# A change to a kernel

A Trainium2 kernel in Tile. Each change is traced through the code before it is run; then its result is given, and at the end why.

## The inputs

From the reference program:

~~~python
D_MODEL = 1024
BATCH = 1
SEQ = 256
DEPTH = 4
N_MIXERS = 3
PLE_DIM = 256
D_FF = 4 * D_MODEL
EPS = 1e-6
NEG_INF = -1e30
S5_GROUP = 16
S5_GROUPS = D_MODEL // S5_GROUP
S5_STATE = 64
S5_CHUNK = 128
FOX_HEADS = 16
FOX_HEAD_DIM = D_MODEL // FOX_HEADS
FOX_IN = 3 * D_MODEL + FOX_HEADS
Q_BLOCK = 128
GLA_HEADS = 4
GLA_KD = D_MODEL // 2
GLA_VD = D_MODEL
GLA_DK = GLA_KD // GLA_HEADS
GLA_DV = GLA_VD // GLA_HEADS
GLA_RANK = 16
GLA_GATE_NORM = 16.0
GLA_CHUNK = 64
GLA_IN = 2 * GLA_KD + 2 * GLA_VD + GLA_RANK
N_A = (DEPTH + 2) // 3
N_B = (DEPTH + 1) // 3
N_C = DEPTH // 3
kernel_name = "hybrid_s5_fox_gla_trunk"
_drawn_inputs = setup_inputs
def setup_inputs(seed: int = 0) -> dict:
    key = jax.random.key(seed)
    ks = iter(jax.random.split(key, 40))
    f32 = jnp.float32
    def nrm(shape, scale):
        return jax.random.normal(next(ks), shape, f32) * scale
    def gain(shape):
        return 1.0 + nrm(shape, 0.02)
    D = D_MODEL
    inputs = {}
    inputs['x'] = nrm((BATCH, SEQ, D), 1.0)
    inputs['p'] = nrm((DEPTH, BATCH, SEQ, PLE_DIM), 1.0)
    inputs['norm_mix'] = gain((DEPTH, D))
    inputs['norm_mlp'] = gain((DEPTH, D))
    inputs['norm_ple'] = gain((DEPTH, D))
    inputs['s5_w_in'] = nrm((N_A, D, D), D ** -0.5)
    inputs['s5_lam_re'] = -0.5 + nrm((N_A, S5_GROUPS, S5_STATE), 0.01)
    inputs['s5_lam_im'] = (math.pi * jnp.arange(S5_STATE, dtype=f32))[None, None, :] + nrm((N_A, S5_GROUPS, S5_STATE), 0.01)
    inputs['s5_log_dt'] = jax.random.uniform(next(ks), (N_A, S5_GROUPS), f32, minval=math.log(1e-3), maxval=math.log(1e-1))
    inputs['s5_b_re'] = nrm((N_A, S5_GROUPS, S5_STATE, S5_GROUP), (2 * S5_GROUP) ** -0.5)
    inputs['s5_b_im'] = nrm((N_A, S5_GROUPS, S5_STATE, S5_GROUP), (2 * S5_GROUP) ** -0.5)
    inputs['s5_c_re'] = nrm((N_A, S5_GROUPS, S5_GROUP, S5_STATE), (S5_STATE) ** -0.5)
    inputs['s5_c_im'] = nrm((N_A, S5_GROUPS, S5_GROUP, S5_STATE), (S5_STATE) ** -0.5)
    inputs['s5_d'] = nrm((N_A, D), 1.0)
    inputs['s5_w_glu'] = nrm((N_A, D, 2 * D), D ** -0.5)
    inputs['s5_w_out'] = nrm((N_A, D, D), D ** -0.5)
    inputs['fox_w_in'] = nrm((N_B, D, FOX_IN), D ** -0.5)
    inputs['fox_b_f'] = jax.random.uniform(next(ks), (N_B, FOX_HEADS), f32, minval=1.0, maxval=5.0)
    inputs['fox_w_out'] = nrm((N_B, D, D), D ** -0.5)
    inputs['gla_w_in'] = nrm((N_C, D, GLA_IN), D ** -0.5)
    inputs['gla_w_g2'] = nrm((N_C, GLA_RANK, GLA_KD), GLA_RANK ** -0.5)
    inputs['gla_b_g'] = nrm((N_C, GLA_KD), 0.1)
    inputs['gla_norm'] = gain((N_C, GLA_VD))
    inputs['gla_w_out'] = nrm((N_C, GLA_VD, D), GLA_VD ** -0.5)
    inputs['mlp_w1'] = nrm((DEPTH, D, D_FF), D ** -0.5)
    inputs['mlp_w2'] = nrm((DEPTH, D_FF, D), D_FF ** -0.5)
    inputs['ple_proj'] = nrm((DEPTH, PLE_DIM, D), PLE_DIM ** -0.5)
    inputs['ple_gate'] = nrm((DEPTH, D, D), D ** -0.5)
    inputs['final_norm'] = gain((D,))
    return inputs
def setup_inputs(seed=0):
    import zlib
    import numpy as np
    out = dict(_drawn_inputs(seed))
    spreads = {}
    factors = {'norm_mix': 3.358,
     'norm_ple': 8.0,
     's5_lam_re': 8.0,
     'gla_b_g': 4.121,
     'gla_norm': 8.0,
     'final_norm': 2.745}
    for name, (base, spread) in spreads.items():
        noise = np.random.default_rng([zlib.crc32(name.encode()), seed]).standard_normal(out[name].shape)
        drawn = base * np.exp(spread * noise) if base else spread * noise
        out[name] = __import__('jax').numpy.asarray(drawn.astype(out[name].dtype))
    for name, factor in factors.items():
        out[name] = (out[name] * factor).astype(out[name].dtype)
    return out
~~~

## The kernel

This version passes the check below. Parts that the changes do not touch are left out, as marked.

~~~python
# ... lines 1 to 5 stand in the diff
from concourse.masks import make_identity
from concourse._compat import with_exitstack
F32 = mybir.dt.float32
F32R = mybir.dt.float32r
BF16 = mybir.dt.bfloat16
AF = mybir.ActivationFunctionType
ALU = mybir.AluOpType
AX = mybir.AxisListType
PSUM = bass.MemoryType.PSUM
# ... lines 15 to 25 stand in the diff
    left, parts = 2.0 * math.pi, []
    for bits in (12, 12, 24):
        m, e = math.frexp(left)
        c = math.ldexp(round(m * 2 ** bits), e - bits)
        parts.append(float(np.float32(c)))
        left -= parts[-1]
    return parts
TURN = _turn()
def drain(steps):
    while True:
        try:
            next(steps)
        except StopIteration as e:
            return e.value
class Trunk:
    def __init__(self, ctx, tc, A):
        self.tc, self.nc, self.A = tc, tc.nc, A
# ... lines 43 to 45 left out
        self.wp = pool("wp", bufs=4)
        self.sc = pool("sc", bufs=2)
        self.dram = pool("dram", bufs=1, space=bass.MemoryType.DRAM)
        self.sm = pool("sm", bufs=4)
        self.pp = pool("pp", bufs=4, space=PSUM)
        self.kept = self.ahead = self.last_unit = None
        self.lo_after = []
        self.pp_done = {}
        P = 128
        const = lambda name, shape, dt=F32: self.const.tile(shape, dt, name=name)
        self.lam = self.s5_load(0)
        self.gains = const("gains", [P, 3 * DEPTH + 1, 8])
        nc.sync.dma_start(self.gains, A["gains"])
        self.HH = [const(f"h{k}", [P, 2, T]) for k in range(4)]
        self.H = [self.HH[k // 2][:, k % 2] for k in range(8)]
        for k in range(4):
            nc.sync.dma_start(self.HH[k], A["xT"][k * 256:(k + 1) * 256, :].rearrange("(k p) t -> p k t", p=P))
        self.ident = const("ident", [P, P])
        make_identity(nc, self.ident)
        self.mhalf = const("mhalf", [P, 1])
        nc.gpsimd.memset(self.mhalf, -0.5)
        self.mean = const("mean", [P, 1])
        nc.gpsimd.memset(self.mean, 1.0 / D)
        self.ones = const("ones", [P, P])
        nc.gpsimd.memset(self.ones, 1.0)
        self.blk = const("blk", [P, 2])
# ... lines 72 to 78 stand in the diff
        nc.gpsimd.memset(self.zero, 0.0)
        self.halfpi = const("halfpi", [P, 1])
# ... lines 81 to 95 stand in the diff
    def t2(self, name, shape=(128, 512), dt=F32, tag="s2"):
        return self.sc.tile(list(shape), dt, name=name, tag=tag, bufs=BUFS[tag])
    def a2(self, name, shape=(128, 512), dt=F32):
        return self.t2(name, shape, dt, "a2")
    def g2(self, name, shape=(128, 512), dt=F32):
        return self.t2(name, shape, dt, "g2")
    def f2(self, name, shape=(128, 2, T), dt=F32):
        return self.t2(name, shape, dt, "s2")
    def t4(self, name, shape=(128, 1024), dt=F32, tag="m4"):
        return self.sc.tile(list(shape), dt, name=name, tag=tag, bufs=BUFS[tag])
    def small(self, name, shape, dt=F32, bufs=2):
        return self.sm.tile(list(shape), dt, name=name, bufs=bufs)
    def psum(self, shape=(128, 512), tag="wk"):
        return self.pp.tile(list(shape), F32, name=tag, tag=tag, bufs=BUFS[tag])
    def ktiles(self, name, n=8, tag="x4"):
        return [self.t4(name, (128, 2, 2, T), F32R, tag) for _ in range(n // 2)]
    def unit(self, src, nk, nc_, scale=None):
        nc = self.nc
        raw = self.wp.tile([128, nk, nc_], F32, name="raw", tag="raw", bufs=BUFS["raw"])
        self.last_unit = nc.sync.dma_start(raw, src.rearrange("(k p) n -> p k n", p=128))
        hi = self.wp.tile([128, nk, nc_], F32R, name="whi", tag="wh", bufs=BUFS["wh"])
        lo = self.wp.tile([128, nk, nc_], F32R, name="wlo", tag="wl", bufs=BUFS["wl"])
# ... lines 118 to 125 left out
    def units(self, w, nk, cb, scale=None):
        for k in range(0, nk, UK):
            yield k, self.unit(w[k * 128:(k + UK) * 128, cb * 512:(cb + 1) * 512], UK, 512, scale)
    def col(self, ps, x, hi, lo, first, last):
        mm = self.nc.tensor.matmul
        mm(ps, hi, x[:, 0], start=first, stop=False, skip_group_check=True)
        mm(ps, hi, x[:, 1], start=False, stop=False, skip_group_check=True)
        self.last_mm = mm(ps, lo, x[:, 0], start=False, stop=last, skip_group_check=True)
    def dense(self, x, w, evac, cbs=(0, 1), scale=None, mid=None, tags=("acc", "acc")):
        nk = 2 * len(x)
        i = 0
        for cb in cbs:
            ps = [self.psum((128, 2, T), tags[cb % 2]) for _ in range(2)]
            for k0, (hi, lo) in self.units(w, nk, cb, scale):
                self.pairs(ps, x, hi, lo, k0, k0 == 0, k0 + UK == nk)
                if mid and i in mid:
                    mid[i]()
                i += 1
            for n in range(2):
                evac(cb * 2 + n, ps[n])
    def pairs(self, ps, x, hi, lo, k, first, last):
        for n in range(4):
            s = slice(n * 128, (n + 1) * 128)
            for i in range(UK):
                self.col(ps[n // 2][:, n % 2], x[(k + i) // 2][:, (k + i) % 2], hi[:, i, s], lo[:, i, s], first and i == n % 2 == 0,
                         last and i == UK - 1)
# ... lines 152 to 160 left out
    def banks(self, tags):
        return [self.psum((128, 2, T), t) for t in tags]
# ... lines 163 to 167 left out
    def rows(self, x, w, cb, evac):
        mm = self.nc.tensor.matmul
        nk = 2 * len(x)
        ps = [self.psum(tag="acc") for _ in range(2)]
        for k0, (hi, lo) in self.units(w, nk, cb):
            for half in range(2):
                t = slice(half * 128, (half + 1) * 128)
                for k in range(UK):
                    a = x[(k0 + k) // 2][:, (k0 + k) % 2]
                    mm(ps[half], a[:, 0, t], hi[:, k], start=k0 + k == 0, stop=False)
                    mm(ps[half], a[:, 0, t], lo[:, k], start=False, stop=False)
# ... lines 179 to 206 stand in the diff
    def split_T(self, src, dst, half, tag="wk"):
        ps = self.psum((128, 4, 128), tag)
        for j in range(4):
            self.nc.tensor.transpose(ps[:, j, :], src[:, j * 128:(j + 1) * 128], self.ident)
        t = slice(half * 128, (half + 1) * 128)
        for j in range(2):
            self.split(ps[:, 2 * j:2 * j + 2], dst[j][:, :, 0, t], dst[j][:, :, 1, t])
# ... lines 214 to 218 left out
    def out_proj(self, x, w):
        def evac(n, ps):
            self.nc.vector.tensor_tensor(self.HH[n], self.HH[n], ps, ALU.add)
        self.dense(x, w, evac, tags=("acc", "wk"))
# ... lines 223 to 230 left out
    def squares(self):
        nc = self.nc
        acc = None
        for k in range(4):
            sq = self.f2("sq")
            nc.scalar.activation(sq, self.HH[k], AF.Square)
            if k:
                nc.vector.tensor_tensor(acc, acc, sq, ALU.add)
            else:
# ... lines 240 to 252 stand in the diff
            if k % 2 == 0:
                sq = self.f2("sq")
                nc.scalar.activation(sq, self.HH[k // 2], AF.Square)
# ... lines 256 to 262 stand in the diff
        nc.vector.tensor_scalar(r, ps, EPS, None, ALU.add)
        if power == -1:
            nc.vector.reciprocal(r, r)
        else:
            nc.gpsimd.tensor_tensor(r, r, self.mhalf.broadcast_to([128, 2]), ALU.pow)
        return r
    def rstd(self, rows):
        nc = self.nc
        ps = self.psum((128, T))
        diag = self.t2("diag", (128, 2, 128))
        for half in range(2):
            nc.vector.tensor_scalar(diag[:, half], self.ident, rows[:, half:half + 1], None, ALU.mult)
        nc.tensor.matmul(ps, self.ones, diag.rearrange("p h t -> p (h t)"), start=True, stop=True)
        r = self.small("rstd", (128, T))
        nc.scalar.copy(r, ps)
        return r
    def scaled(self, row):
        nc = self.nc
        x = self.ktiles("x")
        for k in range(8):
            g = self.gains[:, row, k:k + 1]
            hi, lo = (x[k // 2][:, k % 2, i] for i in range(2))
            nc.scalar.activation(hi, self.H[k], AF.Identity, scale=g)
            nc.vector.scalar_tensor_tensor(lo, self.H[k], g, hi.bitcast(F32), ALU.mult, ALU.subtract)
        return x
    def mlp(self, l):
        nc, A = self.nc, self.A
        x = self.scaled(DEPTH + l)
        sq = self.squares()
        s = {}
        y = r2 = None
        def first(c):
# ... lines 295 to 302 left out
        def second(c, cb):
# ... lines 304 to 307 left out
            for k, (hi, lo) in self.units(A["mlp_w2"][l][c * 512:(c + 1) * 512], 4, cb):
                first, last = c % 4 == k == 0, c % 4 == 3 and k == 2
# ... lines 310 to 324 left out
        for i, step in enumerate(MLP.split()):
            c = int(step[1])
            if step[0] == "f":
                first(c)
                if c == 1:
                    rows = self.rstd_rows(sq, -1)
                if c == 2:
                    r2 = self.rstd(rows)
# ... lines 333 to 336 left out
    def ple_proj(self, l):
        nc, A = self.nc, self.A
        raw = self.a2("praw", (128, 2, T))
        self.load(raw, A["pT"][l].rearrange("(k p) t -> p k t", p=128))
        x = self.ktiles("p", 2, "c4")
        self.split(raw, x[0][:, :, 0], x[0][:, :, 1])
        out = [self.t4("pp", (128, 2, 2, T)) for _ in range(2)]
        self.dense(x, A["ple_proj"][l], lambda n, ps: nc.scalar.copy(out[n // 2][:, n % 2], ps))
        return [out[n // 2][:, n % 2] for n in range(4)]
    def plain_ple_proj(self, l):
# ... lines 347 to 353 stand in the diff
            t = self.t4("pp", (128, 2, 2, T))
            for i in range(2):
                ps = self.psum((128, 2, T), "acc")
                for n in range(2):
                    for k in range(2):
# ... lines 359 to 366 stand in the diff
        x = self.scaled(2 * DEPTH + l)
        sq = self.squares()
        v = {}
        def rows():
            v["rows"] = self.rstd_rows(sq)
        def rstd():
            v["r"] = self.rstd(v["rows"])
        def gate(n, ps):
            z = self.t2("z", (128, 2, T))
            for i in (slice(0, 1), slice(1, 2)) if l == DEPTH - 1 and n > 1 else (slice(0, 2),):
                nc.vector.tensor_tensor(z[:, i], ps[:, i], v["r"].unsqueeze(1).broadcast_to([128, i.stop - i.start, T]), ALU.mult)
                nc.scalar.activation(z[:, i], z[:, i], AF.Sigmoid)
                nc.vector.tensor_tensor(z[:, i], z[:, i], pp[n][:, i], ALU.mult)
                nc.vector.tensor_tensor(self.HH[n][:, i], self.HH[n][:, i], z[:, i], ALU.add)
        self.dense(x, A["ple_gate"][l], gate, mid={1: rows, 2: rstd}, tags=("acc", "wk"))
    def side(self, x, w, out):
        nc = self.nc
        raw = self.t2("sraw", (128, 8, 16))
# ... lines 385 to 387 left out
        ps = self.psum((16, T))
        for k in range(8):
            self.col(ps, x[k // 2][:, k % 2], hl[:, 0, k], hl[:, 1, k], k == 0, k == 7)
        nc.scalar.copy(out, ps)
        return out
    def fox(self, l):
        nc, A = self.nc, self.A
        NH, HD = 16, 64
        x = self.scaled(l)
        sq = self.squares()
        bf = self.small("bf", [NH, 1], bufs=1)
# ... lines 399 to 404 stand in the diff
        nc.vector.tensor_scalar(f, f, bf, None, ALU.add)
        self.log_sigmoid((f, e))
        cf = self.a2("cf", (NH, 2, T))
        nc.gpsimd.memset(e, 1.0)
        nc.vector.tensor_tensor_scan(cf[:, 0], e, f, 0.0, ALU.mult, ALU.add)
        nc.vector.tensor_scalar(cf[:, 1], cf[:, 0], -1.0, None, ALU.mult)
        qk = [[self.t4("aug", (128, 2, 2, T)) for _ in range(4)] for i in range(2)]
# ... lines 412 to 448 left out
        for cb in range(2):
# ... lines 450 to 464 left out
    def gla(self, l):
        nc, A = self.nc, self.A
        NH, DK, DV = 4, 128, 256
        x = self.scaled(l)
        sq = self.squares()
# ... lines 470 to 475 left out
        rows = self.rstd_rows(sq)
# ... lines 477 to 491 left out
        last = chunks(cum)[:, :, :, 63:64]
        kd = self.small("kd", [128, NH, 4, 1])
        nc.scalar.activation(kd, last, AF.Exp, scale=1.0 / 16.0)
        e1, e2, e3 = (self.t4(n, (128, NH, T)) for n in ("e1", "e2", "e3"))
# ... lines 496 to 526 left out
        for half in range(2):
# ... lines 528 to 537 left out
        for half in range(2):
            at = att[half]
            for b in range(2):
# ... lines 541 to 565 left out
                for hh in range(2):
                    junk = self.sc.tile([128, DV], BF16, name="junk", tag="junk", bufs=1)
# ... lines 568 to 575 left out
        for b in range(2):
            def gate(half, ps):
                nc.scalar.activation(sr[:, half], ps, AF.Silu, scale=rows[:, half:half + 1])
# ... lines 579 to 584 left out
    def two(self, dst, a, b, c, d, op, tmp):
        V = self.nc.vector
# ... lines 587 to 593 left out
    def s5_scalars(self, j, late=False):
        nc = self.nc
        V = nc.vector
        lam = self.lam if self.lam is not None else self.s5_load(j)
        self.lam = None
        lr, li, ld = (lam[:, i, :] for i in range(3))
# ... lines 600 to 612 stand in the diff
        V.tensor_scalar(k, k, magic, None, ALU.subtract)
        for c in TURN:
            V.tensor_scalar(t, k, c, None, ALU.mult)
            tt(th, th, t, ALU.subtract)
        sh, ch, sn, cs = new("sh"), new("ch"), new("sn"), new("cs")
        yield
        nc.scalar.activation(sh, th, AF.Sin, scale=0.5)
        V.tensor_scalar(t, th, -1.0, None, ALU.mult)
        yield
        tt(t, t, th, ALU.min)
        nc.scalar.activation(ch, t, AF.Sin, scale=0.5, bias=self.halfpi)
# ... lines 624 to 628 left out
        F = self.small("powers", [128, 2, 4, 32], bufs=1)
# ... lines 630 to 632 left out
        def cmul(dst, x, y, *shape):
            dims = "abc"[:len(shape)]
            tmp = [prod[:, i, :math.prod(shape)].rearrange(f"x ({' '.join(dims)}) -> x {' '.join(dims)}", **dict(zip(dims[1:], shape[1:]))) for i in range(2)]
            self.two(dst[0], x[0], y[0], x[1], y[1], ALU.subtract, tmp[0])
            self.two(dst[1], x[0], y[1], x[1], y[0], ALU.add, tmp[1])
        power = lambda m: (F[:, 0, 3 - m, :], F[:, 1, 3 - m, :])
        are, aim = power(1)
        tt(are, mag, cs, ALU.mult)
        tt(aim, mag, sn, ALU.mult)
        cmul(power(2), power(1), power(1), 32)
# ... lines 643 to 649 stand in the diff
        tt(den, den, t, ALU.add)
        nc.vector.reciprocal(den, den)
        V.tensor_scalar(nr, are, -1.0, None, ALU.add)
        G = self.small("cpow", [128, 4, 2, 5, 8], bufs=1)
        blocks = lambda x: x.rearrange("x (b p) -> x b p", b=4)
        g = lambda m: (G[:, :, 0, m, :], G[:, :, 1, m, :])
        gs = lambda a, b: tuple(G[:, :, i, a:b, :].rearrange("x b m p -> x m b p") for i in range(2))
# ... lines 657 to 661 left out
        a1, a2 = (tuple(blocks(x) for x in power(m)) for m in (1, 2))
        cmul(g(1), g(0), a1, 4, 8)
        yield
        cmul(gs(2, 4), gs(0, 2), tuple(x.unsqueeze(1).broadcast_to([128, 2, 4, 8]) for x in a2), 2, 4, 8)
# ... lines 666 to 668 left out
        F8 = by_pair.rearrange("x p i k -> x i p k")
        ri = lambda f: (f[:, 0], f[:, 1]) if f is F1 else (f[:, 1], f[:, 0])
        c2, s2 = new("c2"), new("s2x")
# ... lines 672 to 681 left out
        at = lambda f, a, b: tuple(x[:, :, a:b] for x in ri(f))
# ... lines 683 to 690 left out
        yield
        cmul(at(F8, 2, 3), at(F8, 1, 2), at(F8, 1, 2), 32, 1)
        cmul(at(F8, 3, 5), at(F8, 1, 3), rep(F8, 2, 2), 32, 2)
        yield
        cmul(at(F8, 5, 8), at(F8, 1, 4), rep(F8, 4, 3), 32, 3)
        r4 = new("r4")
        tt(r4, mag, mag, ALU.mult)
# ... lines 698 to 726 stand in the diff
        if not ahead:
            w = [self.wp.tile([128, 2, 8, 64], F32, name=n, tag=n, bufs=BUFS[n]) for n in ("wh", "wl")]
            f = [t.rearrange("x i p n -> x i (p n)") for t in w]
            nc.vector.tensor_tensor(f[0], bT, cf[:, 0:1].broadcast_to([128, 2, 512]), ALU.mult)
            nc.vector.tensor_tensor(f[1][:, 0], bT[:, 0], cf[:, 1], ALU.mult)
            nc.vector.scalar_tensor_tensor(f[1][:, 1], bT[:, 1], -1.0, cf[:, 1], ALU.mult, ALU.mult)
            return [[w[0][:, 0], w[1][:, 1]], [w[1][:, 0], w[0][:, 1]]]
        win = self.t4("win", (128, 2, 8, 64), tag="c4")
# ... lines 735 to 741 left out
    def s5_rot(self, q, b, ahead=False):
        nc = self.nc
        ps = slice(b * 8, b * 8 + 8)
        rot = self.t4("rot", (128, 8, 2, 64), tag="c4" if ahead else "m4")
        other = self.scratch((8, 2, 64))
        F1 = [q["F1"][:, i, ps, :].unsqueeze(2).broadcast_to([128, 8, 16, 8]) for i in range(2)]
        F8 = q["F8"][:, ps].rearrange("x p i a -> x p (i a)").unsqueeze(3).broadcast_to([128, 8, 16, 8])
# ... lines 749 to 756 left out
    def s5_way_out(self, q, b, bc, ahead=False):
        nc = self.nc
        ps = slice(b * 8, b * 8 + 8)
        Q = self.sc.tile([128, 2, 5, 8, 16], F32, name="qo", tag="qo", bufs=BUFS["qo"])
        other = self.scratch((2, 5, 8, 16))
        pw = q["cpow"][:, b].rearrange("x i m p -> x (i m) p").unsqueeze(3).broadcast_to([128, 10, 8, 16])
        for i, t in enumerate((Q, other)):
            nc.vector.tensor_tensor(t.rearrange("x i m p c -> x (i m) p c"), bc[:, 2 + i].unsqueeze(1).broadcast_to([128, 10, 8, 16]), pw, ALU.mult)
        yield
        f, g = (t.rearrange("x i m p c -> x i (m p c)") for t in (Q, other))
        nc.vector.tensor_tensor(f[:, 0], f[:, 0], g[:, 1], ALU.subtract)
        nc.vector.tensor_tensor(f[:, 1], f[:, 1], g[:, 0], ALU.add)
# ... lines 769 to 775 stand in the diff
        dd = q["d"][:, ps]
        return out, qo, bx, dd
    def s5_inside(self, b, out, qo, bx, dd, ahead=False):
        nc = self.nc
        pk = self.psum((32, 8, 4, 16), "mk")
        nc.tensor.matmul(pk, self.zero[:, 0:32], self.zero, start=True, stop=False, skip_group_check=True)
        for p in range(8):
            for i in range(2):
                nc.tensor.matmul(pk[:, p], bx[:, i, p].rearrange("x g c -> x (g c)"), qo[i][:, 0:4, p, :],
                                 start=False, stop=False, skip_group_check=True)
        nc.tensor.matmul(pk[:, :, 0, :], self.ident[0:32, 0:32], dd, start=False, stop=True, skip_group_check=True)
        kk = self.t2("kk", (32, 8, 4, 16))
        nc.scalar.copy(kk, pk)
        return out, self.keep(b, 3, kk, ahead) if ahead else self.s5_lags(b, kk.rearrange("x p l c -> x p (l c)"), nc.scalar)
    def s5_lags(self, b, kk, queue):
        tm = self.tms[b % len(self.tms)]
        v = tm.rearrange("(x s) p i c -> x s p (i c)", s=4)
        for s in range(4):
            queue.dma_start(v[:, s, :, s * 16:64], kk[:, :, 0:64 - 16 * s])
        return tm
# ... lines 796 to 800 left out
    def keep(self, b, i, t, ahead, at=0):
        if ahead:
            f = self.flat(t)
            self.nc.gpsimd.dma_start(self.kept[0][b, i, 0:f.shape[0], at:at + f.shape[1]], f)
        return t
    def s5_inputs(self, u):
        U = self.t2("U", (128, 8, 64))
        for p in range(8):
# ... lines 809 to 827 stand in the diff
            V.tensor_tensor(t, px.unsqueeze(2).broadcast_to([128, 8, 2, 64]), rot, ALU.mult)
        V.tensor_tensor(R[:, 0], X[:, :, 1], Y[:, :, 0], ALU.add)
        V.tensor_tensor(R[:, 1], X[:, :, 0], Y[:, :, 1], ALU.subtract)
# ... lines 831 to 853 stand in the diff
                for g in range(2):
                    nc.tensor.matmul(py[gs[g], p, :], x[gs[g], p, :], w[gs[g], :, p] if w is not tm else w[gs[g], p], start=start and p == 0,
                                     stop=stop and p == 7, skip_group_check=True)
        add(U, tm, start=True)
        parts = [(t[n], out[i]) for n in range(len(terms[0])) for i, t in enumerate(terms)]
        for n, (t, w) in enumerate(parts):
# ... lines 860 to 876 stand in the diff
        for b in range(4):
            bT, cf, bc = made
            yield
            yield from self.s5_rot(q, b, ahead=True)
            yield
            if parts:
                self.s5_inside(b - 1, *parts, ahead=True)
            yield from self.s5_in(b, bT, cf, ahead=True)
            yield
            parts = yield from self.s5_way_out(q, b, bc, ahead=True)
            if b < 3:
                made = self.s5_fetch(j, q, b + 1)
        yield
        yield
# ... lines 891 to 906 stand in the diff
            nc.sync.dma_start(f, self.kept[0][b, i, :, :f.shape[1]])
# ... lines 908 to 979 stand in the diff
        for k in range(8):
            nc.gpsimd.tensor_scalar(gain[:, k], self.ident, self.gains[:, 3 * DEPTH, k:k + 1], None, ALU.mult)
        ms = self.psum((128, 2))
        hT = [[self.psum((128, 4, 128), tag) for tag in tags] for tags in (("acc", "acc"), ("po", "mk"))]
        sq = [self.t4("sq", (128, 4, T), tag="c4") for _ in range(2)]
        halves = [slice(half * 128, (half + 1) * 128) for half in range(2)]
# ... lines 986 to 988 left out
        for k in range(8):
            s = sq[k // 4][:, k % 4]
            nc.scalar.activation(s, self.H[k], AF.Square)
            for half, t in enumerate(halves):
                last = nc.tensor.matmul(ms[:, half:half + 1], s[:, t], self.mean, start=k == half == 0, stop=k == 7, skip_group_check=True)
# ... lines 994 to 999 left out
        for half in range(2):
# ... lines 1001 to 1009 left out
def trunk_kernel(ctx, tc, A, out, plan=None):
# ... lines 1011 to 1028 left out
    gains = np.concatenate([a["norm_mix"], a["norm_mlp"], a["norm_ple"], a["final_norm"][None]])
# ... lines 1030 to 1046 left out
    bT = lambda v: np.broadcast_to(v.reshape(n, 4, 8, 2, 64, 16).transpose(0, 1, 3, 5, 2, 4)[:, :, :, :, None], (n, 4, 2, 16, 4, 8, 64)).reshape(n, 4, 128, 512)
# ... lines 1048 to 1055 left out
    A = {k: nc.dram_tensor(k, v.shape, mybir.dt.from_np(v.dtype), kind="ExternalInput").ap() for k, v in arrays.items()}
# ... lines 1057 to 1061 left out
~~~

## The check

Each version is built for the chip and then run in the instruction-level simulator with its race detector on. The run must end, and the outputs must be finite and agree with the reference within bounds. A version can fail by a data race, a semaphore race, a deadlock, NaN or inf, wrong values, a read of memory that it has not written, or a refusal by the build. The simulator fills memory that was never written with NaN and refuses most reads of bytes that still belong to an earlier tile. Tile gives a tile its slot at its first write; tiles of one tag take their slots in the order in which the code first writes them, while other ready work may be reordered; a deadlock over slots is found when the kernel is built. The race detector takes semaphore waits and drains, with what follows from them, as order. Queue order serves between TensorE's matmuls and transposes, except in the row-tile case below; on another engine it does not order a compute instruction's write after an earlier compute instruction's read, whatever the distance. It also counts as data races, when nothing orders them, two engines on one PSUM bank and 32-partition quadrant, reads included; two matmuls from different row tiles of one tiling mode into one bank and quadrant; and two Pool instructions in which different Q7 cores both read or both write the same 16 partitions, the cores being counted from each operand's start partition. A wait on an engine's compute instruction covers its earlier compute instructions. Most reads of SBUF or PSUM bytes last written under another tensor's name are refused, padding included.

## Change 1, to the kernel above

~~~diff
--- before.py
+++ after.py
@@ -1,5 +1,5 @@
 import math
-from contextlib import nullcontext
+from contextlib import contextmanager, nullcontext
 import concourse.bass as bass
 import concourse.tile as tile
 from concourse import mybir
@@ -15,11 +15,12 @@
 T, D, FF, DEPTH = 256, 1024, 4096, 4
 EPS = 1e-6
 UK = 2
-BUFS = {"raw": 3, "wh": 4, "wl": 4, "x4": 4, "m4": 6, "win": 1, "c4": 6, "qo": 2, "tm": 3, "s2": 10, "a2": 4, "wt": 4, "g2": 3,
+BUFS = {"raw": 3, "wh": 4, "wl": 4, "x4": 4, "m4": 6, "win": 1, "c4": 6, "qo": 2, "tm": 3, "s2": 10, "a2": 4, "wt": 4, "g2": 2, "bx": 1,
         "acc": 3, "wk": 3, "po": 1, "mk": 1}
-FIRST = "f0 w0 o0 w1 i0 w2 w3 f1 s0 i1 o1 s1 p0 f2 i2 y0 o2 s2 y1 f3 i3 o3 s3"
-LATER = "w0 i0 o0 w1 i1 o1 w2 s0 i2 w3 s1 p3 y0 o2 s2 i3 y1 o3 s3"
-HELD = 2
+FIRST = """n0 w0 z0 w1 z1 w2 w3 f1 u0 w4 w5 r0 i0 x0 o0 f2 u1 w6 k0 s0 w7 e0 r1 i1 f3 y0 t0 p0 x1 o1 g0 u2 p1 k1 l0 s1 a0 p2 e1 r2 i2 y1 t1 p3 x2 o2 g1 u3
+k2 l1 l2 s2 b0 a1 e2 y2 l3 r3 i3 t2 b1 x3 o3 g2 k3 l4 l5 s3 a2 b2 e3 l6 y3 t3 g3 a3 l7 b3"""
+LATER = """h0 h1 c0 w0 h2 n0 w1 h3 z0 f0 q0 w2 h4 z1 w3 h5 u0 w4 h6 w5 u1 h7 l0 x0 w6 s0 f1 q1 w7 u2 e0 l1 x1 p0 y0 u3 s1 t0 p1 g0 a0 e1 f2 q2 l2 x2 b0 y1 s2 t1 p2 g1 a1 l3
+e2 f3 q3 x3 p3 y2 b1 s3 t2 g2 l4 a2 l5 e3 b2 l6 y3 t3 g3 a3 l7 b3"""
 MLP = "f0 f1 f2 s00 f3 s10 s20 s30 s01 s11 f4 s21 f5 s31 s40 f6 f7 s50 s60 s70 s41 s51 s61 s71"
 def _turn():
     import numpy as np
@@ -72,7 +73,7 @@
         nc.gpsimd.affine_select(self.blk[:, 0:1], self.ones[:, :1], [[0, 1]], ALU.is_ge, 0.0, base=63, channel_multiplier=-1)
         nc.gpsimd.affine_select(self.blk[:, 1:2], self.ones[:, :1], [[0, 1]], ALU.is_ge, 0.0, base=-64, channel_multiplier=1)
         self.nblk = const("nblk", [P, 2])
-        nc.gpsimd.tensor_scalar(self.nblk, self.blk, -1.0, None, ALU.mult)
+        nc.scalar.mul(self.nblk, self.blk, -1.0)
         self.eye16 = const("eye16", [32, 16])
         nc.vector.tensor_tensor(self.eye16, self.ident[0:32, 0:16], self.ident[0:32, 16:32], ALU.add)
         self.zero = const("zero", [1, 512], BF16)
@@ -81,15 +82,27 @@
         nc.gpsimd.memset(self.halfpi, math.pi / 2)
         self.tms = [const(f"tm{i}", [P, 8, 4, 16]) for i in range(3)]
         for t in self.tms:
-            nc.gpsimd.memset(t, 0.0)
+            nc.vector.memset(t, 0.0)
+    @contextmanager
+    def in_order(self, *engines):
+        traced = self.nc.cur_bb.bb.instructions
+        before = traced[-1]
+        yield
+        start = next(k for k in reversed(range(len(traced))) if traced[k] is before) + 1
+        for e in engines:
+            last = None
+            for i in [i for i in traced[start:] if i.engine == e]:
+                if last is not None:
+                    self.tc.add_manual_dep(i, last.name, mybir.DependencyInfo(mybir.DependencyClass.NoSync, mybir.DependencyReason.DATA), reason="in_order")
+                last = i
     def masks(self):
         nc, P = self.nc, 128
         const = lambda name, shape, dt=F32: self.const.tile(shape, dt, name=name)
         self.far = const("far", [P, T])
-        nc.gpsimd.memset(self.far, 0.0)
+        self.tc.keep_in_program_order(nc.gpsimd.memset(self.far, 0.0))
         nc.gpsimd.affine_select(self.far, self.far, [[-1, T]], ALU.is_ge, 1e30, base=128, channel_multiplier=1)
         self.causal = const("causal", [P, 4, 64], mybir.dt.int8)
-        nc.gpsimd.memset(self.causal, 1)
+        self.tc.keep_in_program_order(nc.gpsimd.memset(self.causal, 1))
         for c in range(2):
             v = self.causal[c * 64:(c + 1) * 64]
             nc.gpsimd.affine_select(v, v, [[0, 4], [1, 64]], ALU.is_ge, 0, base=0, channel_multiplier=-1)
@@ -179,28 +192,12 @@
                     mm(ps[half], a[:, 1, t], hi[:, k], start=False, stop=k0 + k == nk - 1)
         for half in range(2):
             evac(half, ps[half])
-    def block(self, x, w, b):
-        ps = self.psum((128, 2, T), "acc")
-        for k0 in (0, 4):
-            hi, lo = self.unit(w[k0 * 128:(k0 + 4) * 128, b * 256:(b + 1) * 256], 4, 256)
-            for n in range(2):
-                c = slice(n * 128, (n + 1) * 128)
-                for k in range(4):
-                    self.col(ps[:, n], x[(k0 + k) // 2][:, k % 2], hi[:, k, c], lo[:, k, c], k0 + k == n == 0, k0 + k == 7)
-        return ps
-    def plain_block(self, x, w, b, hold=None):
-        nc = self.nc
-        ps = self.psum((128, 2, T), "acc")
-        for i in range(2):
-            tag = ("raw", "wh", "wl")[(2 * b + i) % 3]
-            raw = self.wp.tile([128, 4, 256], F32, name=tag, tag=tag, bufs=BUFS[tag])
-            self.last_unit = nc.sync.dma_start(raw, w[i * 512:(i + 1) * 512, b * 256:(b + 1) * 256].rearrange("(k p) n -> p k n", p=128))
-            with self.tc.issue_after(hold.ins) if hold and b + i >= HELD else nullcontext():
-                for n in range(2):
-                    for k in range(4):
-                        nc.tensor.matmul(ps[:, n], raw[:, k, n * 128:(n + 1) * 128], x[4 * i + k], start=i == k == n == 0, stop=i == 1 and k == 3,
-                                         skip_group_check=True)
-        return ps
+    def half(self, x, w, i):
+        b, i = i // 2, i % 2
+        tag = ("raw", "wh", "wl")[(2 * b + i) % 3]
+        raw = self.wp.tile([128, 4, 256], F32, name=tag, tag=tag, bufs=BUFS[tag])
+        self.last_unit = self.nc.sync.dma_start(raw, w[i * 512:(i + 1) * 512, b * 256:(b + 1) * 256].rearrange("(k p) n -> p k n", p=128))
+        return raw
     def split(self, src, hi, lo):
         self.nc.scalar.copy(hi, src)
         self.nc.vector.tensor_tensor(lo, src, hi.bitcast(F32), ALU.subtract)
@@ -240,13 +237,14 @@
                 acc = sq
         return acc
     def rstd_rows(self, sq, power=-0.5):
-        nc = self.nc
+        return self.inverse_root(self.mean_squares(sq), power)
+    def mean_squares(self, sq):
         ps = self.psum((128, 2))
         for half in range(2):
             for k in range(2):
-                nc.tensor.matmul(ps[:, half:half + 1], sq[:, k, half * 128:(half + 1) * 128], self.mean, start=k == 0, stop=k == 1)
-        return self.inverse_root(ps, power)
-    def rstd_summed(self):
+                self.nc.tensor.matmul(ps[:, half:half + 1], sq[:, k, half * 128:(half + 1) * 128], self.mean, start=k == 0, stop=k == 1)
+        return ps
+    def summed_squares(self):
         nc = self.nc
         ps = self.psum((128, 2))
         for k in range(8):
@@ -256,7 +254,7 @@
             for half in range(2):
                 nc.tensor.matmul(ps[:, half:half + 1], sq[:, k % 2, half * 128:(half + 1) * 128], self.mean, start=k == half == 0, stop=k == 7,
                                  skip_group_check=True)
-        return self.inverse_root(ps)
+        return ps
     def inverse_root(self, ps, power=-0.5):
         nc = self.nc
         r = self.small("rrow", [128, 2], bufs=4)
@@ -347,7 +345,7 @@
         nc, A = self.nc, self.A
         x = self.a2("praw", (128, 2, T))
         self.load(x, A["pT"][l].rearrange("(k p) t -> p k t", p=128))
-        out = []
+        out = self.pp_done[l] = []
         for cb in range(2):
             raw = self.wp.tile([128, UK, 512], F32, name="raw", tag="raw", bufs=BUFS["raw"])
             self.last_unit = nc.sync.dma_start(raw, A["ple_proj"][l][:, cb * 512:(cb + 1) * 512].rearrange("(k p) n -> p k n", p=128))
@@ -359,8 +357,8 @@
                         c = (2 * i + n) * 128
                         nc.tensor.matmul(ps[:, n], raw[:, k, c:c + 128], x[:, k], start=k == 0, stop=k == 1)
                 nc.scalar.copy(t[:, i], ps)
-            out += [t[:, 0], t[:, 1]]
-        return out
+                out.append(t[:, i])
+                yield
     def ple(self, l):
         nc, A = self.nc, self.A
         pp = self.pp_done.pop(l, None) or self.ple_proj(l)
@@ -399,6 +397,7 @@
         self.load(bf, A["fox_bf"])
         f, e = (self.small(n, (NH, T), bufs=1) for n in ("w1", "w2"))
         rows = self.rstd_rows(sq)
+        self.masks()
         r = self.rstd(rows)
         self.side(x, A["fox_wf"], f)
         nc.vector.tensor_tensor(f, f, r[0:NH], ALU.mult)
@@ -600,13 +599,16 @@
         sd = self.small("sd", [32, 32], bufs=1)
         nc.sync.dma_start(sd, self.A["s5_dT"][j])
         d = self.small("dd", [32, 32, 16], bufs=1)
-        nc.gpsimd.tensor_tensor(d, self.eye16.unsqueeze(1).broadcast_to([32, 32, 16]), sd.unsqueeze(2).broadcast_to([32, 32, 16]), ALU.mult)
+        V.tensor_tensor(d, self.eye16.unsqueeze(1).broadcast_to([32, 32, 16]), sd.unsqueeze(2).broadcast_to([32, 32, 16]), ALU.mult)
         new = lambda name: self.small(name, [128, 32], bufs=1)
         tt = V.tensor_tensor
         dt, mag, th, k, t = new("dt"), new("mag"), new("th"), new("turns"), new("tmp")
         nc.scalar.activation(dt, ld, AF.Exp)
         tt(mag, lr, dt, ALU.mult)
         nc.scalar.activation(mag, mag, AF.Exp)
+        if not late:
+            junk = self.small("junk1", [128, 1], bufs=1)
+            self.tc.keep_in_program_order(nc.scalar.activation(junk, self.halfpi, AF.Sin))
         tt(th, li, dt, ALU.mult)
         magic = 1.5 * 2.0 ** 23
         V.tensor_scalar(k, th, 1.0 / (2.0 * math.pi), magic, ALU.mult, ALU.add)
@@ -643,7 +645,7 @@
         cmul(power(3), power(2), power(1), 32)
         yield
         if not late:
-            tab, mark = self.s5_table(j, F)
+            tab = self.s5_table(j, F)
         den, nr, cre, cim = new("den"), new("nr"), new("cre"), new("cim")
         tt(den, lr, lr, ALU.mult)
         tt(t, li, li, ALU.mult)
@@ -698,29 +700,30 @@
         tt(r4, r4, r4, ALU.mult)
         q = dict(cpow=G, powers=F, r4=r4, F1=F1, F8=by_pair, d=d)
         if not late:
-            q.update(tab=tab, mark=mark)
+            q.update(tab=tab)
         return q
     def s5_table(self, j, F):
         nc = self.nc
         ps = self.psum((128, 2, 128), "mk")
         nc.tensor.matmul(ps.rearrange("p i x -> p (i x)"), self.zero[:, 0:128], self.zero[:, 0:256], start=True, stop=True)
         for i in range(2):
-            mark = nc.tensor.transpose(ps[:, i, :], F[:, i].rearrange("x s p -> x (s p)"), self.ident)
+            nc.tensor.transpose(ps[:, i, :], F[:, i].rearrange("x s p -> x (s p)"), self.ident)
         ct = self.a2("ct", (128, 2, 2, 64))
         nc.scalar.copy(ct.rearrange("x i g n -> x i (g n)"), ps)
         tab = self.dram.tile([2, 4, 4, 2, 8, 64], F32, name=f"tab{j}")
         for i in range(2):
             for g in range(2):
-                nc.gpsimd.dma_start(tab[g, :, :, i].rearrange("s b p n -> (s b) p n"), ct[:, i, g, :])
-        return tab, mark
+                self.last_tab = nc.gpsimd.dma_start(tab[g, :, :, i].rearrange("s b p n -> (s b) p n"), ct[:, i, g, :])
+        return tab
     def s5_fetch(self, j, q, b):
         nc = self.nc
+        bc = self.g2("bc", (128, 4, 8, 16))
+        nc.gpsimd.dma_start(bc, self.A["s5_bc"][j, :, b])
         bT, cf = (self.t4(n, (128, 2, 512), tag="wt") for n in ("bT", "coef"))
-        nc.gpsimd.dma_start(bT, self.A["s5_bT"][j, b])
+        with self.tc.issue_after(self.last_tab.ins):
+            nc.gpsimd.dma_start(bT, self.A["s5_bT"][j, b])
         for g in range(2):
             nc.gpsimd.dma_start(cf[g * 64:(g + 1) * 64], q["tab"][g, :, b].rearrange("s i p n -> s (i p n)").unsqueeze(0).broadcast_to([16, 4, 1024]))
-        bc = self.g2("bc", (128, 4, 8, 16))
-        nc.gpsimd.dma_start(bc, self.A["s5_bc"][j, :, b])
         return bT, cf, bc
     def s5_in(self, b, bT, cf, ahead=False):
         nc = self.nc
@@ -769,7 +772,7 @@
         qo = [Q[:, i] for i in range(2)]
         out = [self.keep(b, 2, qo[i][:, 1:5], ahead, i * 512) for i in range(2)]
         yield
-        bx = self.g2("bx", (128, 2, 8, 2, 16))
+        bx = self.t2("bx", (128, 2, 8, 2, 16), tag="bx")
         for g in range(2):
             nc.scalar.activation(bx[:, 0, :, g, :], bc[:, 0], AF.Identity, scale=self.blk[:, g:g + 1])
             nc.scalar.activation(bx[:, 1, :, g, :], bc[:, 1], AF.Identity, scale=self.nblk[:, g:g + 1])
@@ -809,19 +812,19 @@
             queue = self.nc.scalar if p % 2 else self.nc.sync
             queue.dma_start(U[:, p], u[p % 4 * 32:p % 4 * 32 + 32, p // 4].rearrange("x (s j) -> x s j", s=4))
         return U
-    def s5_states(self, b, U, win, rot, d0, split):
-        nc = self.nc
-        V = nc.vector
+    def s5_way_in(self, U, win):
         xs = []
         for ri in range(2):
-            px = self.psum((128, 8, 64), "acc" if b % 2 else "wk")
+            px = self.psum((128, 8, 64))
             for p in range(8):
                 for i, w in enumerate(win[ri]):
                     for g in range(2):
                         r = slice(g * 64, (g + 1) * 64)
-                        nc.tensor.matmul(px[r, p, :], w[r, p], U[r, p, :], start=i == 0, stop=i == len(win[ri]) - 1, skip_group_check=True)
+                        self.nc.tensor.matmul(px[r, p, :], w[r, p], U[r, p, :], start=i == 0, stop=i == len(win[ri]) - 1, skip_group_check=True)
             xs.append(px)
-        s, c = rot[:, :, 0], rot[:, :, 1]
+        return xs
+    def s5_states(self, xs, rot, d0):
+        V = self.nc.vector
         R, P, W = (self.t4(n, (128, 2, 8, 64), tag="c4") for n in ("R", "P", "W"))
         X, Y = (t.rearrange("x i p j -> x (i p j)").rearrange("x (p i j) -> x p i j", p=8, i=2) for t in (P, W))
         for t, px in zip((X, Y), xs):
@@ -831,23 +834,26 @@
         flat = lambda t: t.rearrange("x p j -> x (p j)")
         for i in range(2):
             V.tensor_tensor_scan(flat(R[:, i]), flat(d0), flat(R[:, i]), 0.0, ALU.mult, ALU.add)
+        return R, P, W
+    def s5_turned(self, R, P, W, rot, split):
+        V = self.nc.vector
+        s, c = rot[:, :, 0], rot[:, :, 1]
         V.memset(P[:, :, :, 0:1], 0.0)
         r, c, s = R[:, :, :, 0:63], c[:, :, 0:63], s[:, :, 0:63]
         V.tensor_tensor(P[:, :, :, 1:64], r, c.unsqueeze(1).broadcast_to([128, 2, 8, 63]), ALU.mult)
         if split:
             V.memset(W[:, :, :, 0:1], 0.0)
             V.tensor_tensor(W[:, 0, :, 1:64], r[:, 1], s, ALU.mult)
-            last = V.scalar_tensor_tensor(W[:, 1, :, 1:64], r[:, 0], -1.0, s, ALU.mult, ALU.mult)
-            self.lo_after.append(last)
-            return U, [[P[:, i], W[:, i]] for i in range(2)]
+            V.scalar_tensor_tensor(W[:, 1, :, 1:64], r[:, 0], -1.0, s, ALU.mult, ALU.mult)
+            return [[P[:, i], W[:, i]] for i in range(2)]
         w = W[:, :, :, 1:64]
         V.tensor_tensor(w, r, s.unsqueeze(1).broadcast_to([128, 2, 8, 63]), ALU.mult)
         V.tensor_tensor(P[:, 0, :, 1:64], P[:, 0, :, 1:64], w[:, 1], ALU.add)
         V.tensor_tensor(P[:, 1, :, 1:64], P[:, 1, :, 1:64], w[:, 0], ALU.subtract)
-        return U, [[P[:, 0]], [P[:, 1]]]
-    def s5_outputs(self, b, U, terms, out, tm, gT):
-        nc = self.nc
-        py = self.psum((128, 8, 64), "po")
+        return [[P[:, 0]], [P[:, 1]]]
+    def s5_outputs(self, U, terms, out, tm):
+        nc = self.nc
+        py = self.psum((128, 8, 64), "mk")
         gs = [slice(g * 64, (g + 1) * 64) for g in range(2)]
         def add(x, w, start=False, stop=False):
             for p in range(8):
@@ -860,17 +866,20 @@
             add(t, w, stop=n == len(parts) - 1)
         G = self.t2("G", (128, 4, 8, 16))
         nc.scalar.activation(G, py.rearrange("x p (i c) -> x i p c", i=4), AF.Gelu_apprx_tanh)
-        pg = self.psum((128, 2, T), "acc")
+        return G
+    def s5_turn_over(self, G, hi):
+        pg = self.psum((128, 2, T), "po")
         for i in range(4):
-            nc.tensor.transpose(pg[:, :, i::4], G[:, i].rearrange("x p c -> x (p c)"), self.ident)
-        self.split(pg, gT[b][:, :, 0], gT[b][:, :, 1])
+            self.nc.tensor.transpose(pg[:, :, i::4], G[:, i].rearrange("x p c -> x (p c)"), self.ident)
+        self.nc.scalar.copy(hi, pg)
+        return pg
     def s5_ahead(self, l):
         j = l // 3
         q = yield from self.s5_scalars(j, late=True)
         self.kept = self.dram.tile([4, 4, 128, 1024], F32, name="kept"), q["r4"]
         yield
         yield
-        q["tab"], _ = self.s5_table(j, q["powers"])
+        q["tab"] = self.s5_table(j, q["powers"])
         made = self.s5_fetch(j, q, 0)
         yield
         parts = None
@@ -891,16 +900,27 @@
         self.s5_inside(3, *parts, ahead=True)
     def s5(self, l):
         nc, A = self.nc, self.A
+        with self.in_order(mybir.EngineType.PE, mybir.EngineType.DVE):
+            gT, last = self.s5_steps(l)
+        m = self.ktiles("glu", tag="m4")
+        self.lo_after = [last]
+        for b, sg in enumerate(self.sg):
+            def left(n, ps):
+                t = sg[n % 2]
+                nc.vector.tensor_tensor(t, ps, t, ALU.mult)
+                self.split(t, m[n][:, :, 0], m[n][:, :, 1])
+            self.dense(gT, A["s5_w_glu"][l // 3], left, (b,), tags=("acc", "wk"))
+        self.lo_after = []
+        self.out_proj(m, A["s5_w_out"][l // 3])
+    def s5_steps(self, l):
+        nc, A = self.nc, self.A
         j = l // 3
         first = self.kept is None
-        us = []
-        def w_in(b):
-            w = A["s5_w_in"][j]
-            ps = self.plain_block(x, w, b, q["mark"]) if first else self.block(x, w, b)
-            u = self.t2("u", (128, 2, 4, 64))
-            nc.vector.tensor_tensor(u.rearrange("x k s j -> x k j s"), ps.rearrange("x k (j s) -> x k j s", s=4),
-                                    r.rearrange("x (j s) -> x j s", s=4).unsqueeze(1).broadcast_to([128, 2, 64, 4]), ALU.mult)
-            us.append(self.s5_inputs(u.rearrange("x k s j -> x k (s j)")))
+        w_in, w_glu = A["s5_w_in"][j], A["s5_w_glu"][j]
+        v = {}
+        us, parts, rots, ins, outs, xs, states, Gs, units = ({} for _ in range(9))
+        gT = []
+        q = {}
         def fetch(b, i, shape, tag):
             t = self.t4("kept", shape, tag=tag)
             f = self.flat(t)
@@ -908,72 +928,112 @@
             return t
         def decay(b):
             d0 = self.t2("decay", (128, 8, 64))
-            nc.scalar.copy(d0, r4[:, b * 8:(b + 1) * 8].unsqueeze(2).broadcast_to([128, 8, 64]))
+            nc.scalar.copy(d0, (q["r4"] if first else self.kept[1])[:, b * 8:(b + 1) * 8].unsqueeze(2).broadcast_to([128, 8, 64]))
             nc.vector.memset(d0[:, :, 0:1], 0.0)
             return d0
-        def make_in(b):
-            d0 = decay(b)
+        def h(i):
+            units["h", i] = self.unit(w_in[i % 2 * 512:(i % 2 + 1) * 512, i // 2 * 256:(i // 2 + 1) * 256], 4, 256)
+        def w(i):
+            b, i = i // 2, i % 2
+            if i == 0:
+                us[b] = self.psum((128, 2, T), "acc")
+            ps = us[b]
             if first:
-                rot = drain(self.s5_rot(q, b))
-                return drain(self.s5_in(b, *parts[b][0:2])), rot, d0
-            win = fetch(b, 0, (128, 2, 8, 64), "win")
-            return [[win[:, i]] for i in range(2)], fetch(b, 1, (128, 8, 2, 64), "m4"), d0
-        def make_out(b):
+                raw = self.half(x, w_in, 2 * b + i)
+            else:
+                hi, lo = units.pop(("h", 2 * b + i))
+            for n in range(2):
+                c = slice(n * 128, (n + 1) * 128)
+                for k in range(4):
+                    if first:
+                        nc.tensor.matmul(ps[:, n], raw[:, k, c], x[4 * i + k], start=i == k == n == 0, stop=i == 1 and k == 3, skip_group_check=True)
+                    else:
+                        self.col(ps[:, n], v["x"][2 * i + k // 2][:, k % 2], hi[:, k, c], lo[:, k, c], i == k == n == 0, i == 1 and k == 3)
+        def u(b):
+            t = self.t2("u", (128, 2, 4, 64))
+            nc.vector.tensor_tensor(t.rearrange("x k s j -> x k j s"), us[b].rearrange("x k (j s) -> x k j s", s=4),
+                                    v["r"].rearrange("x (j s) -> x j s", s=4).unsqueeze(1).broadcast_to([128, 2, 64, 4]), ALU.mult)
+            us[b] = self.s5_inputs(t.rearrange("x k s j -> x k (s j)"))
+        def c(_):
+            v["x"] = self.scaled(l)
+            v["sq"] = self.squares()
+        def n(_):
+            v["ms"] = self.summed_squares() if first else self.mean_squares(v["sq"])
+        def z(i):
             if first:
-                return self.s5_inside(b, *drain(self.s5_way_out(q, b, parts[b][2])))
-            out = fetch(b, 2, (128, 2, 4, 8, 16), "m4")
-            return [out[:, i] for i in range(2)], self.s5_lags(b, self.kept[0][b, 3, 0:32, 0:512].rearrange("x (p f) -> x p f", p=8), nc.sync)
+                if i == 0:
+                    v["scalars"] = self.s5_scalars(j)
+                    for _ in range(4):
+                        next(v["scalars"])
+                    v["rows"] = self.inverse_root(v["ms"])
+                    for _ in range(3):
+                        next(v["scalars"])
+                    return
+                v["r"] = self.rstd(v["rows"])
+                q.update(drain(v["scalars"]))
+                f(0)
+            elif i == 0:
+                v["rows"] = self.inverse_root(v["ms"])
+            else:
+                v["r"] = self.rstd(v["rows"])
+        def f(b):
+            if first:
+                parts[b] = self.s5_fetch(j, q, b)
+            else:
+                win = fetch(b, 0, (128, 2, 8, 64), "win")
+                ins[b] = [[win[:, i]] for i in range(2)]
+                rots[b] = fetch(b, 1, (128, 8, 2, 64), "m4"), decay(b)
+        def q_(b):
+            t = fetch(b, 2, (128, 2, 4, 8, 16), "m4")
+            outs[b] = [t[:, i] for i in range(2)], self.s5_lags(b, self.kept[0][b, 3, 0:32, 0:512].rearrange("x (p f) -> x p f", p=8), nc.sync)
+        def r(b):
+            rots[b] = drain(self.s5_rot(q, b)), decay(b)
+        def i(b):
+            ins[b] = drain(self.s5_in(b, *parts[b][0:2]))
+        def o(b):
+            outs[b] = drain(self.s5_way_out(q, b, parts[b][2]))
+        def k(b):
+            outs[b] = self.s5_inside(b, *outs[b])
+        def x_(b):
+            xs[b] = self.s5_way_in(us[b], ins[b])
+        def s(b):
+            states[b] = self.s5_states(xs[b], *rots[b])
+        def e(b):
+            states[b] = self.s5_turned(*states[b], rots[b][0], first)
+        def y(b):
+            Gs[b] = self.s5_outputs(us[b], states[b], *outs[b])
+        def t(b):
+            gT.extend([] if gT else self.ktiles("g"))
+            Gs[b] = self.s5_turn_over(Gs[b], gT[b][:, :, 0])
+        def g(b):
+            hi, lo = gT[b][:, :, 0], gT[b][:, :, 1]
+            v["last"] = nc.vector.tensor_tensor(lo, Gs[b], hi.bitcast(F32), ALU.subtract)
+        def p(_):
+            if "p" not in v:
+                v["p"] = self.plain_ple_proj(l)
+            next(v["p"])
+        def ahead(i):
+            units[i % 2, i // 2] = self.unit(w_glu[i // 2 * 256:(i // 2 + 1) * 256, (2 + i % 2) * 512:(3 + i % 2) * 512], UK, 512)
+        def gate(cb, b):
+            if b == 0:
+                v[cb] = self.banks(("acc", "wk") if cb else ("acc", "acc"))
+            self.pairs(v[cb], gT, *units.pop((cb, b)), 2 * b, b == 0, b == 3)
+            if b == 3:
+                sg = [self.f2("sg") for _ in range(2)]
+                for d, ps in zip(sg, v[cb]):
+                    nc.scalar.activation(d, ps, AF.Sigmoid)
+                self.sg.append(sg)
+        self.sg = []
         if first:
-            r = self.rstd(self.rstd_summed())
             x = [self.t4("x", (128, 4, T), tag="x4") for _ in range(2)]
             x = [x[k // 4][:, k % 4] for k in range(8)]
-            for k in range(8):
-                nc.scalar.activation(x[k], self.H[k], AF.Identity, scale=self.gains[:, l, k:k + 1])
-            q = drain(self.s5_scalars(j))
-            r4 = q["r4"]
-        else:
-            x = self.scaled(l)
-            r4 = self.kept[1]
-            r = self.rstd(self.rstd_rows(self.squares()))
-        ins, outs, states, gT = [], [], [], []
-        parts = {}
-        def step(what, b):
-            if what == "w":
-                w_in(b)
-            elif what == "f":
-                parts[b] = self.s5_fetch(j, q, b)
-            elif what == "i":
-                ins.append(make_in(b))
-            elif what == "o":
-                outs.append(make_out(b))
-            elif what == "s":
-                states.append(self.s5_states(b, us[b], *ins[b], first))
-            elif what == "p":
-                self.pp_done[l] = self.plain_ple_proj(l) if first else self.ple_proj(l)
-            elif what == "y":
-                gT.extend([] if gT else self.ktiles("g"))
-                self.s5_outputs(b, *states[b], *outs[b], gT)
-        for t in (FIRST if first else LATER).split():
-            step(t[0], int(t[1]))
-        m = self.ktiles("glu", tag="m4")
-        for b in range(2):
-            sg = [None, None]
-            def right(n, ps):
-                sg[n % 2] = self.f2("sg")
-                nc.scalar.activation(sg[n % 2], ps, AF.Sigmoid)
-            def left(n, ps):
-                t = sg[n % 2]
-                nc.vector.tensor_tensor(t, ps, t, ALU.mult)
-                self.split(t, m[n][:, :, 0], m[n][:, :, 1])
-            rest = {i: lambda i=i: self.s5_outputs(2 + i, *states[2 + i], *outs[2 + i], gT) for i in range(2)}
-            rest[2] = lambda: self.lo_after.pop(0) if self.lo_after else None
-            self.lo_after = self.lo_after[-2:]
-            self.dense(gT, A["s5_w_glu"][j], right, (b + 2,), mid=None if b else rest, tags=("acc", "acc") if b else ("wk", "wk"))
-            self.dense(gT, A["s5_w_glu"][j], left, (b,))
-        self.lo_after = []
-        if first:
-            self.masks()
-        self.out_proj(m, A["s5_w_out"][j])
+            for kk in range(8):
+                nc.scalar.activation(x[kk], self.H[kk], AF.Identity, scale=self.gains[:, l, kk:kk + 1])
+        steps = dict(h=h, w=w, u=u, c=c, n=n, z=z, f=f, q=q_, r=r, i=i, o=o, k=k, x=x_, s=s, e=e, y=y, t=t, g=g, p=p, l=ahead, a=lambda b: gate(0, b),
+                     b=lambda b: gate(1, b))
+        for step in (FIRST if first else LATER).split():
+            steps[step[0]](int(step[1]))
+        return gT, v["last"]
     def final(self, out):
         nc = self.nc
         gain = self.t4("gain", (128, 8, 128))
~~~

### Trace

1. The hunks, in order.
   - BUFS: `g2` goes 3 to 2, and `bx` is a new tag with 1 slot. `acc` 3, `wk` 3, `po` 1 and `mk` 1 stay.
   - FIRST and LATER become finer step strings, and HELD goes.
   - `nblk` is made on ScalarE. The `tms` memsets move to VectorE.
   - `in_order` adds NoSync edges along each named engine. `masks` marks its memsets and is now called from `fox`.
   - `block` and `plain_block` go; `half` only loads.
   - `rstd_rows` is split into `mean_squares` and `inverse_root`.
   - `plain_ple_proj` becomes a generator that yields after each bank.
   - `d` is built on VectorE, and an early Sin writes `junk1`.
   - `s5_table` records `last_tab`. `s5_fetch` loads `bc` first and puts `bT` behind `last_tab`. `bx` takes its own tag.
   - `s5_states` splits into way_in, states and turned. `px` is always `wk`; `py` moves to `mk`, `pg` to `po`.
   - `s5` wraps `s5_steps` in `in_order(PE, DVE)`. The right half of the GLU becomes `gate(cb, b)`, interleaved with the other steps.

2. `nblk`: `nc.scalar.mul(self.nblk, self.blk, -1.0)` reads `blk`, which the Pool `affine_select` calls write, and both operands are SBUF fp32. Tile puts the wait between the two engines. The `tms` memset on VectorE writes SBUF fp32. Both are legal.

3. `masks` in `fox`: `far` and `causal` are written by a memset, then by selects under the same names. The caller moved from the end of the first `s5` to `fox`, right after `rstd_rows`. If `fox` is the first user, the bytes are written before the read; the uses are in left-out lines, so nothing more rests on them.

4. `d` on VectorE: both broadcasts are SBUF operands at partition 0, 32 partitions, so they share a quadrant. The inputs are `eye16` and the loaded `sd`. Closed.

5. `s5_fetch`, slots of `g2`: only `bc` is seen to use the tag now. FIRST fetches `f0` inside `z1`, then `f1`, and `f2` comes after `o0`, whose ScalarE reads of `bc` are the last of block 0. So `bc` 2 takes slot 0 once block 0 is done. `f3` follows `o1`? The string has `f2 u1 w6 k0 s0 w7 e0 r1 i1 f3 y0 t0 p0 x1 o1`, so `f3` precedes `o1`, with `bc` 1 and `bc` 2 live. The `f3` load waits on the Pool queue until `o1` has read `bc` 1. `o1` needs no Pool work after `f3`: `way_out` with ahead False makes no `keep` DMA. That wait can be met.

6. PSUM `wk` in FIRST: `ms` (n0), the rstd bank (z1), then two `px` per `x`. `x0` is read by `s0`, before `x1`; `x1` by `s1`, before `x2`; `x2` by `s2`, before `b0` and `x3`. `b0` holds one `wk`, and `x3` takes the other two. 3 slots suffice.

7. `mk` and `po` in FIRST: `mk` goes table, `pk` 0 (k0), `py` 0 (y0), `pk` 1, `py` 1, and so on. Each is evacuated by ScalarE before the next is written. `po` holds `pg` b from `t`b to `g`b, and `g0` precedes `t1`. Closed.

8. PSUM `acc`, 3 slots, who holds what?
   - `w` takes one at even i (`us[b] = self.psum((128, 2, T), "acc")`), freed by the DVE read in `u`b.
   - `p` takes one per `next`: `ps = self.psum((128, 2, T), "acc")`, freed by the `nc.scalar.copy` before the yield.
   - `gate(0, 0)` takes two: `self.banks(("acc", "wk") if cb else ("acc", "acc"))`. They are read only at `if b == 3`, in `a3`.
   - `gate(1, 0)` takes one more, read only in `b3`.

9. FIRST by hand. `w0`, `w2`, `w4` fill slots 0, 1, 2. `u0` frees slot 0 before `w4`; `u1` frees slot 1; `w6` takes slot 0 for `us[3]`. `p0` takes slot 1 and frees it. `u2` frees slot 2, and `p1` passes. Then `a0`: `pairs` with n from 0 to 3 writes `ps[0]` and `ps[1]`, so slots 1 and 2 go to the gate until `a3`. Slot 0 still holds `us[3]`, because `u3` stands much later: `a0 p2 e1 r2 i2 y1 t1 p3 x2 o2 g1 u3`. So `p2` asks for a fourth `acc` bank with all three held.

10. Could `us[3]` be freed before `p2` regardless of the string? `u3` is a VectorE instruction, and `in_order(mybir.EngineType.PE, mybir.EngineType.DVE)` chains each instruction to the previous one on its engine (`self.tc.add_manual_dep(i, last.name, ...)`). So `u3` follows `g1` on VectorE. `g1` reads `Gs[1]`, the `pg` that the TensorE transposes of `t1` write. Those transposes follow the matmuls of `p2` in the TensorE chain. The cycle: `p2` needs slot 0, slot 0 needs `u3`, `u3` needs `g1`, `g1` needs `t1`, `t1` needs `p2`. The other two slots need `a3`, also after `p2` on TensorE. Nothing breaks it.

11. The same count in LATER. `u3` comes before `a0`, so `us[3]` is gone. `a0` takes two `acc` and `b0` the third, with its `wk`. Then `b0 y1 s2 t1 p2` makes `p2` ask for `acc` again, and its holders are read only in `a3` and `b3`, after `p2` in the TensorE chain. It blocks too, without needing the VectorE chain.

12. Could `p2` come ahead of `a0` by reordering? Tiles of one tag are first written in code order, and the chain fixes TensorE order besides. Could a `p` bank carry another tag? The generator's line names `"acc"`, and no hunk changes it. The Trainium skill's PSUM page gives 8 banks of 2 KiB per partition, and 3 + 3 + 1 + 1 takes all 8. A `(128, 2, 256)` fp32 tile is 2048 bytes, one whole bank, so no tile shares one.

13. Remaining places: names in `s5_steps`. `q` is a dict and `q_` the step; `x` is the list, bound before `w` runs, and `x_` the step; `f(0)` in `z` resolves to the function. `junk1` is written and never read. `in_order` finds its start by identity in `traced`; how the builder returns those objects is not shown, so nothing is inferred from it.

14. Weighing. The one fault found is the slot cycle on `acc`: it holds on every schedule, at `p2` of layer 0 and again at `p2` of the later S5 layer. Slot cycles are found when the kernel is built, before any value, race or NaN could show. The forecast is a deadlock over `acc`.

Verdict before the run: it deadlocks (chance of passing: 4 in 100).

### Result

The version deadlocked.

~~~text
DeadlockException: Deadlock detected!
Tile F8_2964 (needed by I-3193, InstMemset from kernel.py::689) is waiting for a slot of tag 'F8' (without tag= or offset=, a tile's tag is its name) of pool 'sm' (bufs=1); all of that tag's slots are held by F8_279.
Tile bc_3556 (needed by I-3557, InstDMACopy from kernel.py::721) is waiting for a slot of tag 'g2' of pool 'sc' (bufs=2); all of that tag's slots are held by bc_493, bc_585.
Tile raw_1253 (needed by I-1254, InstDMACopy from kernel.py::128) is waiting for a slot of tag 'raw' (without tag= or offset=, a tile's tag is its name) of pool 'wp' (bufs=3); all of that tag's slots are held by raw_1094, raw_1100, raw_857.
Tile acc_860 (needed by I-861, InstMatmult from kernel.py::358) is waiting for a slot of tag 'acc' (without tag= or offset=, a tile's tag is its name) of pool 'pp' (bufs=3); all of that tag's slots are held by acc_511, acc_831, acc_832.
Tile bx_1375 (needed by I-1376, InstActivation from kernel.py::777) is waiting for a slot of tag 'bx' (without tag= or offset=, a tile's tag is its name) of pool 'sc' (bufs=1); all of that tag's slots are held by bx_1052.
If the tiles on a line above must be live at the same time, raise bufs= for their tag or give some of them another tag.
  line 1118, in kernel: with tile.TileContext(nc, schedule_with_timeline_sim=True) as tc:
~~~

## Trying a fix

Steps 8 to 11 found this: acc_860, needed at kernel.py::358, is the bank of p2 in FIRST; acc_511 is us[3], and acc_831 and acc_832 are the banks of a0. Both strings must place p2 and p3 before a0; more acc banks would exceed PSUM.

~~~diff
--- before.py
+++ after.py
@@ -18,8 +18,8 @@
 BUFS = {"raw": 3, "wh": 4, "wl": 4, "x4": 4, "m4": 6, "win": 1, "c4": 6, "qo": 2, "tm": 3, "s2": 10, "a2": 4, "wt": 4, "g2": 2, "bx": 1,
         "acc": 3, "wk": 3, "po": 1, "mk": 1}
-FIRST = """n0 w0 z0 w1 z1 w2 w3 f1 u0 w4 w5 r0 i0 x0 o0 f2 u1 w6 k0 s0 w7 e0 r1 i1 f3 y0 t0 p0 x1 o1 g0 u2 p1 k1 l0 s1 a0 p2 e1 r2 i2 y1 t1 p3 x2 o2 g1 u3
+FIRST = """n0 w0 z0 w1 z1 w2 w3 f1 u0 w4 w5 r0 i0 x0 o0 f2 u1 w6 k0 s0 w7 e0 r1 i1 f3 y0 t0 p0 x1 o1 g0 u2 p1 k1 l0 p2 s1 p3 a0 e1 r2 i2 y1 t1 x2 o2 g1 u3
 k2 l1 l2 s2 b0 a1 e2 y2 l3 r3 i3 t2 b1 x3 o3 g2 k3 l4 l5 s3 a2 b2 e3 l6 y3 t3 g3 a3 l7 b3"""
-LATER = """h0 h1 c0 w0 h2 n0 w1 h3 z0 f0 q0 w2 h4 z1 w3 h5 u0 w4 h6 w5 u1 h7 l0 x0 w6 s0 f1 q1 w7 u2 e0 l1 x1 p0 y0 u3 s1 t0 p1 g0 a0 e1 f2 q2 l2 x2 b0 y1 s2 t1 p2 g1 a1 l3
-e2 f3 q3 x3 p3 y2 b1 s3 t2 g2 l4 a2 l5 e3 b2 l6 y3 t3 g3 a3 l7 b3"""
+LATER = """h0 h1 c0 w0 h2 n0 w1 h3 z0 f0 q0 w2 h4 z1 w3 h5 u0 w4 h6 w5 u1 h7 l0 x0 w6 s0 f1 q1 w7 u2 e0 l1 x1 p0 y0 u3 s1 t0 p1 g0 p2 p3 a0 e1 f2 q2 l2 x2 b0 y1 s2 t1 g1 a1 l3
+e2 f3 q3 x3 y2 b1 s3 t2 g2 l4 a2 l5 e3 b2 l6 y3 t3 g3 a3 l7 b3"""
 MLP = "f0 f1 f2 s00 f3 s10 s20 s30 s01 s11 f4 s21 f5 s31 s40 f6 f7 s50 s60 s70 s41 s51 s61 s71"
 def _turn():
~~~

In FIRST, p2 and p3 each take and free an acc bank while only us[3] is live; a0 then takes two, and u3 frees the third before b0. In LATER, us[3] is gone before a0. The second pp tile lives earlier, which gives at most five counted m4 tiles of six in LATER. Likely remaining risks are the left-out scratch tags and a fault that the build's deadlock hid. Chance of passing: 77 in 100.

The patched version passed the check.

The run confirms that the reordered strings build and pass; the patched version was not run on a chip. The patch cures the fault and gives up the placement of `p2` and `p3` among the gate steps. "Both strings must place p2 and p3 before a0" is too strong: with `u3` moved ahead of `p2` in FIRST, and `p2` and `p3` ahead of `b0` in LATER, a slot is free too. No run tested the LATER hunk alone.

## Why change 1 failed

The rule, from the code and the build's slot accounting: when every slot of a tag is held, a step that asks for one can be served only if some holder's last use is not ordered behind that step. Here `in_order` fixes the TensorE and VectorE chains.

In the old kernel the same `"acc"` line was safe: each `u` read followed its block's matmuls at once, all of `p` ran as one step, and `dense` took the gate banks after `p`.

On a chip. The build stops while the instructions are being ordered, so no program exists and nothing reaches a chip.

The trace in hindsight. Steps 8 to 10 decided it and hold: `acc` is full with `us[3]` and two gate banks when `p2` asks, and the chain runs through `u3`, `g1`, `t1` and `p2`.

The message settles step 9's count of three holders. Step 11, the same stall in LATER, was not run by itself; its count of two banks from `a0` and one from `b0` holds, and the patched version removes it by placing `p2` and `p3` before `a0`. The doubt in step 13 about identity in `traced` is settled too: the search in `in_order` is a `next` without a default, which would have raised had it found nothing, and the build reached ordering.

To carry over. When steps are interleaved by a string under in-order engine chains, count each tag's live tiles at every step, from first write to last use in the chain. Where a step asks for a slot while all are held, check that some holder's last use is not ordered behind that step.
